# A change to a kernel

A Trainium2 kernel in Tile for eight cores. Each change is traced through the code before it is run; then its result is given, and at the end why.

## The inputs

From the reference program:

~~~python
D_MODEL = 2048
BATCH = 1
SEQ = 256
DEPTH = 1
CHUNK = 64
EPS = 1e-6
NEG_INF = -1e30
GMLP_BLOCK = 128
GMLP_GROUPS = 8
GMLP_WIDTH = 1024
GMLP_GROUP_DIM = GMLP_WIDTH // GMLP_GROUPS
ATT_HEADS = 16
ATT_HEAD_DIM = 64
ATT_WIDTH = ATT_HEADS * ATT_HEAD_DIM
LEFT_CHUNKS = 8
BAND = LEFT_CHUNKS + 1
MAX_REL = 256
N_BRANCH = 2
IN_COLS = 2 * GMLP_WIDTH + 3 * ATT_WIDTH + N_BRANCH * D_MODEL
N_GROUPS = 4
EXPERTS_PER_GROUP = 8
TOP_K = 2
D_EXPERT = 512
N_MOD = 6
kernel_name = 'hybrid_gmlp_bandattn_hmoe_adaln'
_drawn_inputs = setup_float32
def setup_float32(seed: int = 0) -> dict:
    key = jax.random.key(0)
    ks = jax.random.split(key, 24)
    f32 = jnp.float32
    L, D = DEPTH, D_MODEL
    def nrm(k, shape, scale):
        return jax.random.normal(k, shape, f32) * scale
    return {
        'x': nrm(ks[0], (BATCH, SEQ, D), 1.0),
        'c': nrm(ks[1], (BATCH, D), 1.0),
        'ada_w': nrm(ks[2], (L, D, N_MOD * D), 0.5 * D ** -0.5),
        'ada_b': nrm(ks[3], (L, N_MOD * D), 0.02),
        'norm1_g': 1.0 + nrm(ks[4], (L, D), 0.1),
        'w_in': nrm(ks[5], (L, D, IN_COLS), D ** -0.5),
        'gmlp_ln_g': 1.0 + nrm(ks[6], (L, GMLP_WIDTH), 0.1),
        'gmlp_ln_b': nrm(ks[7], (L, GMLP_WIDTH), 0.02),
        'gmlp_w_s': nrm(ks[8], (L, GMLP_GROUPS, GMLP_BLOCK, GMLP_BLOCK), GMLP_BLOCK ** -0.5),
        'gmlp_b_s': 1.0 + nrm(ks[9], (L, GMLP_GROUPS, GMLP_BLOCK), 0.1),
        'rel_bias': nrm(ks[10], (L, ATT_HEADS, 2 * MAX_REL + 1), 0.5),
        'w_branch_a': nrm(ks[11], (L, GMLP_WIDTH, D), GMLP_WIDTH ** -0.5),
        'w_branch_b': nrm(ks[12], (L, ATT_WIDTH, D), ATT_WIDTH ** -0.5),
        'w_out': nrm(ks[13], (L, D, D), D ** -0.5),
        'norm2_g': 1.0 + nrm(ks[14], (L, D), 0.1),
        'w_group': nrm(ks[15], (L, D, N_GROUPS), D ** -0.5),
        'w_expert': nrm(ks[16], (L, N_GROUPS, D, EXPERTS_PER_GROUP), D ** -0.5),
        'w1': nrm(ks[17], (L, N_GROUPS, EXPERTS_PER_GROUP, D, D_EXPERT), D ** -0.5),
        'w3': nrm(ks[18], (L, N_GROUPS, EXPERTS_PER_GROUP, D, D_EXPERT), D ** -0.5),
        'w2': nrm(ks[19], (L, N_GROUPS, EXPERTS_PER_GROUP, D_EXPERT, D), D_EXPERT ** -0.5),
        'final_g': 1.0 + nrm(ks[20], (D,), 0.1),
    }
def setup_float32(seed=0):
    import zlib
    import numpy as np
    out = dict(_drawn_inputs(seed))
    spreads = {}
    factors = {'ada_b': 2.756,
     'gmlp_ln_g': 4.019,
     'gmlp_ln_b': 30.306,
     'gmlp_b_s': 4.245,
     'rel_bias': 3.328}
    for name, (base, spread) in spreads.items():
        noise = np.random.default_rng([zlib.crc32(name.encode()), seed]).standard_normal(out[name].shape)
        drawn = base * np.exp(spread * noise) if base else spread * noise
        out[name] = jnp.asarray(drawn.astype(out[name].dtype))
    for name, factor in factors.items():
        out[name] = (out[name] * factor).astype(out[name].dtype)
    return out
def setup_inputs():
    return {k: jnp.asarray(v).astype(jnp.bfloat16) for k, v in setup_float32(0).items()}
~~~

## The kernel

This version passes the check below.

~~~python
import contextlib
import concourse.bass as bass
from concourse import mybir
from concourse.masks import make_identity
G = [list(range(8))]
F32 = mybir.dt.float32
BF = mybir.dt.bfloat16
ALU = mybir.AluOpType
AF = mybir.ActivationFunctionType
AX = mybir.AxisListType
EPS = 1e-6
DEPTH = 3
BUFS = 25
CAP = 128
NEG = -1e30
def input_shard_spec():
    ax = ("core_a", "core_b", "hbm")
    return {
        "c": (None, ax),
        "ada_w": (None, ax, None),
        "norm2_g": (None, ax),
        "gmlp_ln_g": (None, ax),
        "gmlp_ln_b": (None, ax),
        "gmlp_w_s": (None, ax, None, None),
        "gmlp_b_s": (None, ax, None),
        "rel_bias": (None, ax, None),
        "w_branch_a": (None, None, ax),
        "w_branch_b": (None, None, ax),
        "w_out": (None, None, ax),
        "w_group": (None, ax, None),
        "w_expert": (None, None, ax, None),
        "w1": (None, None, ax, None, None),
        "w3": (None, None, ax, None, None),
        "w2": (None, None, ax, None, None),
        "final_g": (ax,),
    }
class Stream:
    def __init__(self, tc, pool, bufs):
        self.tc, self.nc, self.pool, self.bufs = tc, tc.nc, pool, bufs
        self.srcs, self.tiles, self.used, self.gone, self.dmas = [], [], 0, set(), []
    def load(self, dst, src):
        d = self.nc.sync.dma_start(out=dst, in_=src)
        if len(self.dmas) >= DEPTH:
            self.tc.add_manual_dep(d.ins, self.dmas[-DEPTH].ins.name, mybir.DependencyInfo(mybir.DependencyClass.Sync, mybir.DependencyReason.DATA), reason="queue depth")
        self.dmas.append(d)
    def add(self, shape, src, cut=1):
        self.srcs.append((shape, src, cut))
        return len(self.srcs) - 1
    def pump(self):
        while len(self.tiles) < len(self.srcs) and len(self.tiles) < self.used + self.bufs:
            shape, src, cut = self.srcs[len(self.tiles)]
            t = self.pool.tile(shape, BF, name=f"w{len(self.tiles)}", tag="w")
            n = shape[1] // cut
            for i in range(cut):
                sl = slice(i * n, (i + 1) * n)
                self.load(t[:, sl], src[:, sl])
            self.tiles.append(t)
    def get(self, i):
        assert i < len(self.tiles), (i, len(self.tiles))
        return self.tiles[i]
    def done(self, i):
        self.gone.add(i)
        while self.used in self.gone:
            self.used += 1
        self.pump()
def kernel(tc, ins, outs):
    nc = tc.nc
    out = outs[0]
    pid = nc.sync.partition_id()
    pv = nc.vector.partition_id()
    V, A, P_, GP = nc.vector, nc.scalar, nc.tensor, nc.gpsimd
    ET = mybir.EngineType
    with contextlib.ExitStack() as st:
        wpool = st.enter_context(tc.tile_pool(name="w", bufs=BUFS))
        sb = st.enter_context(tc.tile_pool(name="sb", bufs=1))
        ps = st.enter_context(tc.tile_pool(name="ps", bufs=8, space=bass.MemoryType.PSUM))
        st.enter_context(tc.manual_schedule(engines={ET.SP, ET.PE, ET.DVE, ET.Activation}))
        def T(shape, dt=F32, name=None, bufs=1, tag=None):
            return sb.tile(shape, dt, name=name, tag=tag or name, bufs=bufs)
        def PS(shape, dt=F32, name="p"):
            return ps.tile(shape, dt, name=name, tag="ps")
        def xchg(dst, src, name, rearrange=None):
            with tc.collective(replica_groups=G, shared_outs=[dst], sems=1, stream=name) as cc:
                (recv,) = cc.sems
                kw = {"rearrange": "R p S f -> S p R f"} if rearrange else {"repeat": "R p f -> S p R f"}
                cc.remote_dma_broadcast_einops(dst, src, remote_sem=recv, **kw)
                cc.wait_inc(recv, 16, acquire=[dst])
        ws = Stream(tc, wpool, BUFS)
        x, ada, win = ins["x"], ins["ada_w"], ins["w_in"]
        xt = T([128, 2, 2048], BF, "xt", tag="b8", bufs=3)
        for tt in range(2):
            ws.load(xt[:, tt, :], x[0, tt * 128:(tt + 1) * 128, :])
        def adat(i):
            return ws.add([128, 2, 1024], ada[0, :, i * 1024:(i + 1) * 1024].rearrange("(k p) f -> p k f", p=128))
        def wcol(base):
            return ws.add([128, 16, 128], win[0, :, bass.ds(pid * 128 + base, 128)].rearrange("(k p) f -> p k f", p=128), 2)
        adaA = [adat(i) for i in range(4)]
        wv, wq, wk, wvb, wu = [wcol(b) for b in (1024, 2048, 3072, 4096, 0)]
        wgt = [ws.add([128, 8, 256], win[0, h * 1024:(h + 1) * 1024, bass.ds(pid * 256 + b, 256)].rearrange("(k p) f -> p k f", p=128))
               for b in (5120, 7168) for h in range(2)]
        wa = ws.add([128, 8, 256], ins["w_branch_a"][0].rearrange("(k p) f -> p k f", p=128))
        wb = ws.add([128, 8, 256], ins["w_branch_b"][0].rearrange("(k p) f -> p k f", p=128))
        wo = [ws.add([128, 8, 256], ins["w_out"][0, h * 1024:(h + 1) * 1024, :].rearrange("(k p) f -> p k f", p=128)) for h in range(2)]
        adaB = [adat(i) for i in range(4, 10)]
        adaC = [adat(i) for i in range(10, 12)]
        ew = []
        for g in range(4):
            w1t = [ws.add([128, 4, 512], ins["w1"][0, g, 0, h * 512:(h + 1) * 512, :].rearrange("(k p) f -> p k f", p=128)) for h in range(4)]
            w3t = [ws.add([128, 4, 512], ins["w3"][0, g, 0, h * 512:(h + 1) * 512, :].rearrange("(k p) f -> p k f", p=128)) for h in range(4)]
            w2t = [ws.add([128, 2048], ins["w2"][0, g, 0, h * 128:(h + 1) * 128, :]) for h in range(4)]
            ew.append((w1t, w3t, w2t))
        ws.pump()
        rows = T([116, 128], BF, "rows")
        crow = T([2, 128], BF, "crow")
        A.dma_start(out=crow[:], in_=ins["c"][0].rearrange("(n f) -> n f", f=128))
        A.dma_start(out=rows[0:96, :], in_=ins["ada_b"][0].rearrange("(n f) -> n f", f=128))
        A.dma_start(out=rows[96:112, :], in_=ins["norm1_g"][0].rearrange("(n f) -> n f", f=128))
        A.dma_start(out=rows[112:114, :], in_=ins["norm2_g"][0].rearrange("(n f) -> n f", f=128))
        idf = T([128, 128], F32, "idf")
        make_identity(nc, idf[:])
        mhalf = T([128, 2], F32, "mhalf")
        GP.memset(mhalf[:], -0.5)
        one1 = T([128, 1], F32, "one1")
        V.memset(one1[:], 1.0)
        wsrc = T([128, 512], BF, "wsrc")
        V.memset(wsrc[:], 0.0)
        onesb = T([128, 128], BF, "onesb")
        V.memset(onesb[:], 1.0)
        onesf = T([128, 128], F32, "onesf")
        V.memset(onesf[:], 1.0)
        idb = T([128, 128], BF, "idb")
        V.tensor_copy(idb[:], idf[:])
        dum = T([128, 1], F32, "dum")
        A.activation(dum[:], one1[:], AF.Gelu)
        def rsqrt(dst, src):
            GP.tensor_tensor(out=dst, in0=src, in1=mhalf[:], op=ALU.pow)
        def warm(n):
            p = PS([128, 512], F32, "warm")
            for _ in range(n):
                P_.matmul(p[:], lhsT=wsrc[:, 0:128], rhs=wsrc[:], start=True, stop=True)
        pcT = PS([128, 2], BF, "pcT")
        P_.transpose(pcT[:], crow[:], idb[0:2, 0:2])
        th = T([128, 2], F32, "th")
        A.activation(th[:], pcT[:], AF.Tanh, scale=0.5)
        ch = T([128, 2], F32, "ch")
        V.tensor_scalar(ch[:], pcT[:], 0.5, None, op0=ALU.mult)
        cs = T([128, 2], BF, "cs")
        V.scalar_tensor_tensor(cs[:], in0=th[:], scalar=1.0, in1=ch[:], op0=ALU.add, op1=ALU.mult)
        rp = PS([128, 116], BF, "rp")
        P_.transpose(rp[:], rows[:], idb[0:116, 0:116])
        vecs = T([128, 116], F32, "vecs")
        V.tensor_copy(vecs[:, 0:114], rp[:, 0:114])
        ab8 = T([128, 96], F32, "ab8")
        V.tensor_scalar(ab8[:], vecs[:, 0:96], 0.125, None, op0=ALU.mult)
        ss = T([128, 2], F32, "ss")
        scr = T([128, 2048], BF, "scr", tag="b4", bufs=5)
        scr1 = T([128, 2048], BF, "scr1", tag="b4", bufs=5)
        scr2 = T([128, 256], BF, "scr2")
        A.activation(scr[:], xt[:, 0, :], AF.Square, accum_out=ss[:, 0:1])
        V.scalar_tensor_tensor(scr1[:], in0=xt[:, 1, :], scalar=1.0, in1=xt[:, 1, :], op0=ALU.mult, op1=ALU.mult, accum_out=ss[:, 1:2])
        rin = T([128, 2], F32, "rin")
        V.tensor_scalar(rin[:], ss[:], 1.0 / 2048, EPS, op0=ALU.mult, op1=ALU.add)
        rstd1 = T([128, 2], F32, "rstd1")
        rsqrt(rstd1[:], rin[:])
        xn = T([128, 2, 2048], BF, "xn", tag="b8", bufs=3)
        for tt in range(2):
            V.tensor_scalar(xn[:, tt, :], xt[:, tt, :], rstd1[:, tt:tt + 1], None, op0=ALU.mult)
        xo = T([128, 2, 256], BF, "xo")
        V.tensor_copy(xo[:], xt[:, :, bass.ds(pv * 256, 256)])
        psA = PS([128, 32], F32, "psA")
        def mvA(i):
            w = ws.get(adaA[i])
            for j in range(8):
                m = i * 8 + j
                for k in range(2):
                    P_.matmul(psA[:, m:m + 1], lhsT=w[:, k, j * 128:(j + 1) * 128], rhs=cs[:, k:k + 1], start=k == 0, stop=k == 1)
            ws.done(adaA[i])
        hT0 = T([128, 16, 256], BF, "hT0", tag="b8", bufs=3)
        def xposes(q):
            tp = PS([128, 4, 256], BF, "tp")
            for j in range(4):
                for tt in range(2):
                    k = q * 4 + j
                    P_.transpose(tp[:, j, tt * 128:(tt + 1) * 128], xn[:, tt, k * 128:(k + 1) * 128], idb[:])
            if q % 2:
                A.copy(hT0[:, q * 4:q * 4 + 4, :], tp[:])
            else:
                V.tensor_copy(hT0[:, q * 4:q * 4 + 4, :], tp[:])
        mvA(0)
        mvA(1)
        mvA(2)
        xposes(0)
        xposes(1)
        mvA(3)
        mAs = T([128, 32], F32, "mAs")
        V.tensor_tensor(out=mAs[:], in0=psA[:], in1=ab8[:, 0:32], op=ALU.add)
        xposes(2)
        xposes(3)
        mAr = T([128, 8, 32], F32, "mAr")
        xchg(mAr[:], mAs[:], "modA")
        wsp = T([128, 128], BF, "wsp")
        GP.dma_start(out=wsp[:], in_=ins["gmlp_w_s"][0, 0])
        lng = T([128, 128], BF, "lng")
        GP.dma_start(out=lng[:], in_=ins["gmlp_ln_g"][0].partition_broadcast(128))
        lnb = T([128, 128], BF, "lnb")
        GP.dma_start(out=lnb[:], in_=ins["gmlp_ln_b"][0].partition_broadcast(128))
        H = T([128, 2, 2, 128], BF, "H")
        rb = ins["rel_bias"][0, 0:2, :]
        GP.dma_start(out=H[:], in_=bass.AP(rb.tensor, rb.offset + 129, [[1, 128], [513, 2], [128, 2], [1, 128]]))
        bsb = T([128, 128], BF, "bsb")
        GP.dma_start(out=bsb[:], in_=ins["gmlp_b_s"][0, 0].partition_broadcast(128))
        J = T([128, 128], BF, "J")
        GP.memset(J[:], 0.0)
        GP.affine_select(out=J[:], in_=J[:], compare_op=ALU.not_equal, fill=1.0, base=-127, pattern=[[1, 128]], channel_multiplier=1)
        U = T([128, 128], BF, "U")
        GP.memset(U[:], 1.0)
        GP.affine_select(out=U[:], in_=U[:], compare_op=ALU.is_gt, fill=0.0, base=0, pattern=[[1, 128]], channel_multiplier=-1)
        iot = T([128, 128], BF, "iot")
        GP.iota(iot[:], pattern=[[1, 128]], base=1, channel_multiplier=0, allow_small_or_imprecise_dtypes=True)
        warm(8)
        mA = T([128, 32], F32, "mA")
        V.tensor_reduce(out=mA[:], in_=mAr[:].rearrange("p r f -> p f r"), axis=AX.X, op=ALU.add)
        A1 = T([128, 16], F32, "A1")
        V.scalar_tensor_tensor(A1[:], in0=mA[:, 16:32], scalar=1.0, in1=vecs[:, 96:112], op0=ALU.add, op1=ALU.mult)
        hT = T([128, 16, 256], BF, "hT", tag="b8", bufs=3)
        for k in range(16):
            if k % 4 == 3:
                A.activation(hT[:, k, :], hT0[:, k, :], AF.Identity, bias=mA[:, k:k + 1], scale=A1[:, k:k + 1])
            else:
                V.tensor_scalar(hT[:, k, :], hT0[:, k, :], A1[:, k:k + 1], mA[:, k:k + 1], op0=ALU.mult, op1=ALU.add)
        def tokmajor(wi):
            w = ws.get(wi)
            p = PS([128, 2, 128], F32, "ptm")
            for tt in range(2):
                for k in range(16):
                    P_.matmul(p[:, tt, :], lhsT=hT[:, k, tt * 128:(tt + 1) * 128], rhs=w[:, k, :], start=k == 0, stop=k == 15)
            ws.done(wi)
            return p
        def chmajor(wi):
            w = ws.get(wi)
            p = PS([128, 256], F32, "pcm")
            for k in range(16):
                P_.matmul(p[:], lhsT=w[:, k, :], rhs=hT[:, k, :], start=k == 0, stop=k == 15)
            ws.done(wi)
            return p
        pv_ = tokmajor(wv)
        vg = T([128, 2, 128], F32, "vg")
        lst = T([128, 2, 2], F32, "lst")
        for tt in range(2):
            A.activation(vg[:, tt, :], pv_[:, tt, :], AF.Gelu, accum_out=lst[:, tt, 0:1])
            V.scalar_tensor_tensor(scr2[:, 0:128], in0=vg[:, tt, :], scalar=1.0, in1=vg[:, tt, :], op0=ALU.mult, op1=ALU.mult, accum_out=lst[:, tt, 1:2])
        A.activation(dum[:], one1[:], AF.Exp)
        lsr = T([128, 8, 4], F32, "lsr")
        xchg(lsr[:], lst[:].rearrange("p a b -> p (a b)"), "ln")
        V.memset(H[0:64, :, 0, 0:64], NEG)
        pq = chmajor(wq)
        qT = T([128, 256], BF, "qT")
        V.tensor_scalar(qT[:], pq[:], 0.125, None, op0=ALU.mult)
        pk = chmajor(wk)
        kT = T([128, 256], BF, "kT")
        V.tensor_copy(kT[:], pk[:])
        SC = []
        for h in range(2):
            hs = slice(h * 64, h * 64 + 64)
            sc = PS([128, 384], F32, "sc")
            for i, (q, kk, off) in enumerate(((0, 0, 0), (1, 0, 1), (1, 1, 0))):
                reg = sc[:, i * 128:(i + 1) * 128]
                P_.matmul(reg, lhsT=qT[hs, q * 128:(q + 1) * 128], rhs=kT[hs, kk * 128:(kk + 1) * 128], start=True, stop=False)
                P_.matmul(reg, lhsT=H[:, h, off, :], rhs=J[:], start=False, stop=True)
            SC.append(sc)
        nmx = T([128, 2, 2], F32, "nmx")
        sme = T([128, 2, 2], F32, "sme")
        pex = T([128, 2, 384], BF, "pex")
        prb = T([128, 2, 384], BF, "prb")
        QS = ((0, slice(0, 128)), (1, slice(128, 384)))
        for h in range(2):
            for qt, sl in QS:
                V.tensor_reduce(out=nmx[:, h, qt:qt + 1], in_=SC[h][:, sl], axis=AX.X, op=ALU.max, negate=True)
                A.activation(pex[:, h, sl], SC[h][:, sl], AF.Exp, bias=nmx[:, h, qt:qt + 1], accum_out=sme[:, h, qt:qt + 1])
        pvb = tokmajor(wvb)
        vb = T([128, 2, 128], BF, "vb")
        A.copy(vb[:], pvb[:])
        for h in range(2):
            V.reciprocal(sme[:, h, :], sme[:, h, :])
            for qt, sl in QS:
                V.tensor_scalar(prb[:, h, sl], pex[:, h, sl], sme[:, h, qt:qt + 1], None, op0=ALU.mult)
        ls = T([128, 2, 2], F32, "ls")
        V.tensor_reduce(out=ls[:].rearrange("p a b -> p (a b)"), in_=lsr[:].rearrange("p r f -> p f r"), axis=AX.X, op=ALU.add)
        V.tensor_scalar(ls[:], ls[:], 1.0 / 1024, None, op0=ALU.mult)
        mu2 = T([128, 2], F32, "mu2")
        V.tensor_tensor(out=mu2[:], in0=ls[:, :, 0], in1=ls[:, :, 0], op=ALU.mult)
        var = T([128, 2], F32, "var")
        V.scalar_tensor_tensor(var[:], in0=ls[:, :, 1], scalar=EPS, in1=mu2[:], op0=ALU.add, op1=ALU.subtract)
        V.tensor_scalar(var[:], var[:], EPS, None, op0=ALU.max)
        rstdl = T([128, 2], F32, "rstdl")
        rsqrt(rstdl[:], var[:])
        pT = T([128, 2, 3, 128], BF, "pT")
        for h in range(2):
            tpp = PS([128, 3, 128], BF, "tpp")
            for i in range(3):
                P_.transpose(tpp[:, i, :], prb[:, h, i * 128:(i + 1) * 128], idb[:])
            if h:
                A.copy(pT[:, h], tpp[:])
            else:
                V.tensor_copy(pT[:, h], tpp[:])
        vn = T([128, 2, 128], BF, "vn")
        vt = T([128, 2, 128], F32, "vt")
        for tt in range(2):
            V.tensor_scalar(vt[:, tt, :], vg[:, tt, :], ls[:, tt, 0:1], rstdl[:, tt:tt + 1], op0=ALU.subtract, op1=ALU.mult)
        GP.tensor_tensor(out=vt[:], in0=vt[:], in1=lng[:].unsqueeze(1).to_broadcast([128, 2, 128]), op=ALU.mult)
        GP.tensor_tensor(out=vn[:], in0=vt[:], in1=lnb[:].unsqueeze(1).to_broadcast([128, 2, 128]), op=ALU.add)
        pu = chmajor(wu)
        ug = T([128, 256], F32, "ug")
        A.activation(ug[:], pu[:], AF.Gelu)
        yb = T([128, 256], BF, "yb")
        py = PS([128, 256], F32, "py")
        for h in range(2):
            hs = slice(h * 64, h * 64 + 64)
            P_.matmul(py[hs, 0:128], lhsT=vb[:, 0, hs], rhs=pT[:, h, 0, :], start=True, stop=True)
            P_.matmul(py[hs, 128:256], lhsT=vb[:, 0, hs], rhs=pT[:, h, 1, :], start=True, stop=False)
            P_.matmul(py[hs, 128:256], lhsT=vb[:, 1, hs], rhs=pT[:, h, 2, :], start=False, stop=True)
        V.tensor_copy(yb[:], py[:])
        ybr = T([128, 8, 256], BF, "ybr", tag="b4", bufs=5)
        xchg(ybr[:], yb[:], "yb")
        wtp = PS([128, 128], BF, "wtp")
        P_.transpose(wtp[:], wsp[:], idb[:])
        WT = T([128, 128], BF, "WT")
        V.tensor_copy(WT[:], wtp[:])
        V.memset(WT[64:128, 0:64], 0.0)
        pm = PS([128, 2, 128], F32, "pm")
        for nb in range(2):
            P_.matmul(pm[:, nb, :], lhsT=vn[:, nb, :], rhs=WT[:], start=True, stop=True)
        ya = T([128, 256], BF, "ya")
        yt = T([128, 2, 128], F32, "yt")
        V.tensor_tensor(out=yt[:], in0=pm[:], in1=bsb[:].unsqueeze(1).to_broadcast([128, 2, 128]), op=ALU.add)
        V.tensor_tensor(out=ya[:], in0=yt[:].rearrange("p a b -> p (a b)"), in1=ug[:], op=ALU.mult)
        yar = T([128, 8, 256], BF, "yar", tag="b4", bufs=5)
        xchg(yar[:], ya[:], "ya")
        Wr = T([128, 2, 36], BF, "Wr")
        GP.dma_start(out=Wr[:, :, 0:4], in_=ins["w_group"][0].rearrange("(k p) f -> p k f", p=128))
        for g in range(4):
            GP.dma_start(out=Wr[:, :, 4 + 8 * g:12 + 8 * g], in_=ins["w_expert"][0, g].rearrange("(k p) f -> p k f", p=128))
        fgb = T([128, 256], BF, "fgb")
        GP.dma_start(out=fgb[:], in_=ins["final_g"][:].partition_broadcast(128))
        tg = T([128, 4, 256], F32, "tg", tag="b4", bufs=5)
        for gi in range(2):
            wA, wB = ws.get(wgt[gi * 2]), ws.get(wgt[gi * 2 + 1])
            pg = PS([128, 2, 256], F32, "pg")
            for dt in range(2):
                for k in range(16):
                    P_.matmul(pg[:, dt, :], lhsT=(wA, wB)[k // 8][:, k % 8, dt * 128:(dt + 1) * 128], rhs=hT[:, k, :], start=k == 0, stop=k == 15)
            A.activation(tg[:, gi * 2:gi * 2 + 2, :], pg[:], AF.Tanh, scale=0.5)
            ws.done(wgt[gi * 2])
            ws.done(wgt[gi * 2 + 1])
        def branch(w, yr, dt):
            p = PS([128, 256], F32, "pb")
            for k in range(8):
                P_.matmul(p[:], lhsT=w[:, k, dt * 128:(dt + 1) * 128], rhs=yr[:, k, :], start=k == 0, stop=k == 7)
            return p
        t1 = T([128, 2, 256], F32, "t1")
        t2 = T([128, 2, 256], F32, "t2")
        pre = T([128, 512], BF, "pre")
        for dt in range(2):
            p = branch(ws.get(wb), ybr, dt)
            V.scalar_tensor_tensor(t1[:, dt, :], in0=tg[:, 2 + dt, :], scalar=1.0, in1=p[:], op0=ALU.add, op1=ALU.mult)
        ws.done(wb)
        for dt in range(2):
            p = branch(ws.get(wa), yar, dt)
            V.scalar_tensor_tensor(t2[:, dt, :], in0=tg[:, dt, :], scalar=1.0, in1=p[:], op0=ALU.add, op1=ALU.mult)
            V.tensor_tensor(out=pre[:, dt * 256:(dt + 1) * 256], in0=t1[:, dt, :], in1=t2[:, dt, :], op=ALU.add)
        ws.done(wa)
        prer = T([128, 8, 512], BF, "prer", tag="b8", bufs=3)
        xchg(prer[:], pre[:], "pre")
        xoT = T([128, 2, 256], F32, "xoT")
        pxo = PS([128, 2, 256], BF, "pxo")
        for dt in range(2):
            for tt in range(2):
                P_.transpose(pxo[:, dt, tt * 128:(tt + 1) * 128], xo[:, tt, dt * 128:(dt + 1) * 128], idb[:])
        V.tensor_copy(xoT[:], pxo[:])
        def modB(tiles, m0, np_, name):
            pb_ = PS([128, 8, np_ * 2], F32, "ps" + name)
            for i, ti in enumerate(tiles):
                w = ws.get(ti)
                for j in range(8):
                    m = i * 8 + j
                    part, s, dt = m // 16, (m % 16) // 2, m % 2
                    for k in range(2):
                        P_.matmul(pb_[:, s, part * 2 + dt:part * 2 + dt + 1], lhsT=w[:, k, j * 128:(j + 1) * 128], rhs=cs[:, k:k + 1], start=k == 0, stop=k == 1)
                ws.done(ti)
            snd = T([128, 8, np_ * 2], F32, name + "s")
            V.tensor_tensor(out=snd[:].rearrange("p s (a t) -> p s a t", t=2), in0=pb_[:].rearrange("p s (a t) -> p s a t", t=2),
                            in1=ab8[:, m0:m0 + 16 * np_].rearrange("p (a s t) -> p s a t", s=8, t=2), op=ALU.add)
            rcv = T([128, 8, np_ * 2], F32, name + "r")
            xchg(rcv[:], snd[:], name, True)
            return rcv
        def modB2(rcv, np_, name):
            m = T([128, np_ * 2], F32, name)
            V.tensor_reduce(out=m[:], in_=rcv[:].rearrange("p r f -> p f r"), axis=AX.X, op=ALU.add)
            return m
        def wout(dt):
            p = PS([128, 256], F32, "po")
            for k in range(16):
                P_.matmul(p[:], lhsT=ws.get(wo[k // 8])[:, k % 8, dt * 128:(dt + 1) * 128],
                          rhs=prer[:, k // 2, (k % 2) * 256:(k % 2) * 256 + 256], start=k == 0, stop=k == 15)
            return p
        rB = modB(adaB, 32, 3, "mB")
        po = [wout(dt) for dt in range(2)]
        ws.done(wo[0])
        ws.done(wo[1])
        mB = modB2(rB, 3, "mB")
        g1h = T([128, 2], F32, "g1h")
        V.tensor_scalar(g1h[:], mB[:, 0:2], 0.5, None, op0=ALU.mult)
        A2 = T([128, 2], F32, "A2")
        V.scalar_tensor_tensor(A2[:], in0=mB[:, 4:6], scalar=1.0, in1=vecs[:, 112:114], op0=ALU.add, op1=ALU.mult)
        WrA = T([128, 2, 36], BF, "WrA")
        B2b = T([128, 2, 128], BF, "B2b")
        for dt in range(2):
            V.tensor_scalar(WrA[:, dt, :], Wr[:, dt, :], A2[:, dt:dt + 1], None, op0=ALU.mult)
            V.tensor_scalar(B2b[:, dt, :], onesf[:], mB[:, 2 + dt:3 + dt], None, op0=ALU.mult)
        lgs = T([128, 110], F32, "lgs")
        x2T = T([128, 2, 256], F32, "x2T")
        x2b = T([128, 2, 256], BF, "x2b")
        sq = T([128, 2, 256], BF, "sq")
        for dt in range(2):
            V.scalar_tensor_tensor(x2T[:, dt, :], in0=po[dt][:], scalar=g1h[:, dt:dt + 1], in1=xoT[:, dt, :], op0=ALU.mult, op1=ALU.add)
            A.copy(x2b[:, dt, :], x2T[:, dt, :])
            V.tensor_tensor(out=sq[:, dt, :], in0=x2T[:, dt, :], in1=x2T[:, dt, :], op=ALU.mult)
        pc = PS([128, 36], F32, "pc")
        for dt in range(2):
            P_.matmul(pc[:], lhsT=B2b[:, dt, :], rhs=Wr[:, dt, :], start=dt == 0, stop=dt == 1)
        A.copy(lgs[:, 74:110], pc[:])
        pl = PS([128, 2, 37], F32, "pl")
        for tt in range(2):
            for dt in range(2):
                P_.matmul(pl[:, tt, 0:36], lhsT=x2b[:, dt, tt * 128:(tt + 1) * 128], rhs=WrA[:, dt, :], start=dt == 0, stop=dt == 1)
            for dt in range(2):
                P_.matmul(pl[:, tt, 36:37], lhsT=sq[:, dt, tt * 128:(tt + 1) * 128], rhs=onesb[:, 0:1], start=dt == 0, stop=dt == 1)
        V.tensor_copy(lgs[:, 0:74], pl[:].rearrange("p a b -> p (a b)"))
        lgr = T([128, 8, 110], F32, "lgr")
        xchg(lgr[:], lgs[:], "lg")
        px2 = PS([128, 2, 256], F32, "px2")
        for tt in range(2):
            for dt in range(2):
                P_.transpose(px2[:, tt, dt * 128:(dt + 1) * 128], x2T[:, dt, tt * 128:(tt + 1) * 128], idf[:])
        x2 = T([128, 2, 256], F32, "x2")
        A.copy(x2[:], px2[:])
        A.activation(dum[:], one1[:], AF.Exp)
        rC = modB(adaC, 80, 1, "mC")
        warm(8)
        lg = T([128, 110], F32, "lg")
        V.tensor_reduce(out=lg[:], in_=lgr[:].rearrange("p r f -> p f r"), axis=AX.X, op=ALU.add)
        lgv = lg[:, 0:74].rearrange("p (t f) -> p t f", t=2)
        rin2 = T([128, 2], F32, "rin2")
        V.tensor_scalar(rin2[:], lgv[:, :, 36], 1.0 / 2048, EPS, op0=ALU.mult, op1=ALU.add)
        rstd2 = T([128, 2], F32, "rstd2")
        rsqrt(rstd2[:], rin2[:])
        L = T([128, 2, 36], F32, "L")
        xs = T([128, 2, 256], BF, "xs")
        for tt in range(2):
            V.scalar_tensor_tensor(L[:, tt, :], in0=lgv[:, tt, 0:36], scalar=rstd2[:, tt:tt + 1], in1=lg[:, 74:110], op0=ALU.mult, op1=ALU.add)
            A.activation(xs[:, tt, :], x2[:, tt, :], AF.Copy, scale=rstd2[:, tt:tt + 1])
        gmx = T([128, 2, 1], F32, "gmx")
        V.tensor_reduce(out=gmx[:], in_=L[:, :, 0:4], axis=AX.X, op=ALU.max)
        pen = T([128, 2, 4], F32, "pen")
        V.tensor_tensor(out=pen[:], in0=L[:, :, 0:4], in1=gmx[:].to_broadcast([128, 2, 4]), op=ALU.is_ge)
        V.tensor_scalar(pen[:], pen[:], 1.0, 1e30, op0=ALU.subtract, op1=ALU.mult)
        em = T([128, 2, 4, 8], F32, "em")
        V.tensor_tensor(out=em[:], in0=L[:, :, 4:36].rearrange("p t (g e) -> p t g e", g=4), in1=pen[:].unsqueeze(3).to_broadcast([128, 2, 4, 8]), op=ALU.add)
        top = T([128, 2, 8], F32, "top")
        emf = em[:].rearrange("p t g e -> p t (g e)")
        for tt in range(2):
            V.max(out=top[:, tt, :], in_=emf[:, tt, :])
        sel = T([128, 2, 32], F32, "sel")
        V.tensor_tensor(out=sel[:], in0=emf, in1=top[:, :, 1:2].to_broadcast([128, 2, 32]), op=ALU.is_ge)
        selR = T([128, 2, 8], BF, "selR")
        V.tensor_reduce(out=selR[:], in_=sel[:].rearrange("p t (g e) -> p t e g", g=4), axis=AX.X, op=ALU.max)
        pp = PS([128, 16], F32, "pp")
        selRf = selR[:].rearrange("p t e -> p (t e)")
        P_.matmul(pp[:, 0:8], lhsT=U[:], rhs=selRf[:, 0:8], start=True, stop=True)
        P_.matmul(pp[:, 8:16], lhsT=U[:], rhs=selRf[:, 8:16], start=True, stop=False)
        P_.matmul(pp[:, 8:16], lhsT=onesb[:], rhs=selRf[:, 0:8], start=False, stop=True)
        pn = PS([128, 8], F32, "pn")
        P_.matmul(pn[:], lhsT=onesb[:], rhs=selRf[:, 0:8], start=True, stop=False)
        P_.matmul(pn[:], lhsT=onesb[:], rhs=selRf[:, 8:16], start=False, stop=True)
        posm = T([128, 16], F32, "posm")
        V.scalar_tensor_tensor(posm[:], in0=pp[:], scalar=1.0, in1=selRf, op0=ALU.add, op1=ALU.mult)
        Pm = T([128, 2, 8, 128], BF, "Pm", tag="b4", bufs=5)
        for hf in range(2):
            for tt in range(2):
                for r in range(hf * 4, hf * 4 + 4):
                    V.tensor_scalar(Pm[:, tt, r, :], iot[:], posm[:, tt * 8 + r:tt * 8 + r + 1], None, op0=ALU.is_equal)
        xd = T([128, 8, 2, 128], BF, "xd", tag="b4", bufs=5)
        for hf in range(2):
            for dt in range(2):
                p = PS([128, 4, 128], F32, "pd")
                for tt in range(2):
                    P_.matmul(p[:].rearrange("p a b -> p (a b)"), lhsT=xs[:, tt, dt * 128:(dt + 1) * 128],
                              rhs=Pm[:, tt, hf * 4:hf * 4 + 4, :].rearrange("p a b -> p (a b)"), start=tt == 0, stop=tt == 1)
                if dt:
                    A.activation(xd[:, hf * 4:hf * 4 + 4, dt, :], p[:], AF.Identity, bias=mB[:, 2 + dt:3 + dt], scale=A2[:, dt:dt + 1])
                else:
                    V.tensor_scalar(xd[:, hf * 4:hf * 4 + 4, dt, :], p[:], A2[:, dt:dt + 1], mB[:, 2 + dt:3 + dt], op0=ALU.mult, op1=ALU.add)
        XT = T([128, 8, 256], BF, "XT", tag="b4", bufs=5)
        xchg(XT[:], xd[:].rearrange("p s a b -> p s (a b)"), "xd", True)
        most = T([128, 1], F32, "most")
        V.tensor_reduce(out=most[:], in_=pn[:], axis=AX.X, op=ALU.max)
        mosti = T([128, 1], mybir.dt.int32, "mosti")
        V.tensor_copy(mosti[:], most[:])
        mC = modB2(rC, 1, "mC")
        def gate2(name):
            dg = T([128, 2, 128], F32, "dg" + name)
            g = T([128, 256], F32, "g2b" + name)
            p = PS([128, 256], F32, "pg2")
            for dt in range(2):
                V.tensor_scalar(dg[:, dt, :], idf[:], mC[:, dt:dt + 1], None, op0=ALU.mult)
                P_.matmul(p[:, dt * 128:(dt + 1) * 128], lhsT=onesf[:], rhs=dg[:, dt, :], start=True, stop=True)
            V.tensor_copy(g[:], p[:])
            return g
        E = T([128, 2, 36], F32, "E")
        V.tensor_tensor(out=E[:, :, 0:32], in0=emf, in1=top[:, :, 0:1].to_broadcast([128, 2, 32]), op=ALU.subtract)
        V.tensor_tensor(out=E[:, :, 32:36], in0=L[:, :, 0:4], in1=gmx[:].to_broadcast([128, 2, 4]), op=ALU.subtract)
        A.activation(E[:], E[:], AF.Exp)
        A.activation(dum[:], one1[:], AF.Silu)
        den = T([128, 2, 2], F32, "den")
        V.tensor_reduce(out=den[:, :, 1:2], in_=E[:, :, 32:36], axis=AX.X, op=ALU.add)
        V.tensor_tensor(out=E[:, :, 0:32], in0=E[:, :, 0:32], in1=sel[:], op=ALU.mult)
        V.tensor_reduce(out=den[:, :, 0:1], in_=E[:, :, 0:32], axis=AX.X, op=ALU.add)
        wgt_ = T([128, 2, 1], F32, "wgt_")
        V.tensor_tensor(out=wgt_[:], in0=den[:, :, 0:1], in1=den[:, :, 1:2], op=ALU.mult)
        V.reciprocal(wgt_[:], wgt_[:])
        cmb = T([128, 2, 32], F32, "cmb")
        V.tensor_tensor(out=cmb[:], in0=E[:, :, 0:32], in1=wgt_[:].to_broadcast([128, 2, 32]), op=ALU.mult)
        cmo = T([128, 2, 4, 1], BF, "cmo")
        V.tensor_copy(cmo[:], cmb[:].rearrange("p t (g e) -> p t g e", g=4)[:, :, :, bass.ds(pv, 1)])
        Po = T([128, 2, 1, 128], BF, "Po")
        V.tensor_copy(Po[:], Pm[:, :, bass.ds(pv, 1), :])
        def spill():
            room = [T([128, 2, 2048], BF, f"room{i}", tag="b8", bufs=3) for i in range(3)]
            def W(i, n):
                return room[i // 2][:, i % 2, :].rearrange("p (a b) -> p a b", a=n)
            wi = 0
            io2 = T([128, 128], F32, "io2")
            GP.iota(io2[:], pattern=[[1, 128]], base=CAP + 1, channel_multiplier=0, allow_small_or_imprecise_dtypes=True)
            Pm2 = W(0, 16).rearrange("p (t r) f -> p t r f", t=2)
            for tt in range(2):
                for r in range(8):
                    V.tensor_scalar(Pm2[:, tt, r, :], io2[:], posm[:, tt * 8 + r:tt * 8 + r + 1], None, op0=ALU.is_equal)
            xd2 = W(1, 16).rearrange("p (r t) f -> p r t f", r=8)
            for hf in range(2):
                for dt in range(2):
                    p = PS([128, 4, 128], F32, "pd2")
                    for tt in range(2):
                        P_.matmul(p[:].rearrange("p a b -> p (a b)"), lhsT=xs[:, tt, dt * 128:(dt + 1) * 128],
                                  rhs=Pm2[:, tt, hf * 4:hf * 4 + 4, :].rearrange("p a b -> p (a b)"), start=tt == 0, stop=tt == 1)
                    V.tensor_scalar(xd2[:, hf * 4:hf * 4 + 4, dt, :], p[:], A2[:, dt:dt + 1], mB[:, 2 + dt:3 + dt], op0=ALU.mult, op1=ALU.add)
            XT2 = W(2, 8)
            xchg(XT2, xd2.rearrange("p s a b -> p s (a b)"), "xd2", True)
            Po2 = T([128, 2, 1, 128], BF, "Po2")
            V.tensor_copy(Po2[:], Pm2[:, :, bass.ds(pv, 1), :])
            pcw2 = PS([128, 4], F32, "pcw2")
            for tt in range(2):
                P_.matmul(pcw2[:], lhsT=Po2[:, tt, 0, :], rhs=cmo[:, tt, :, 0], start=tt == 0, stop=tt == 1)
            cw2 = T([128, 4], F32, "cw2")
            V.tensor_copy(cw2[:], pcw2[:])
            PT2 = W(3, 16).rearrange("p (r t) f -> p r t f", r=8)
            for q in range(2):
                tp2 = PS([128, 4, 2, 128], BF, "tp3")
                for r in range(4):
                    for tt in range(2):
                        P_.transpose(tp2[:, r, tt, :], Pm2[:, tt, q * 4 + r, :], idb[:])
                V.tensor_copy(PT2[:, q * 4:q * 4 + 4], tp2[:])
            Y2 = [PS([128, 512], F32, f"Z{n}") for n in range(4)]
            for g in range(4):
                pu2 = []
                for w in ("w1", "w3"):
                    p = PS([128, 512], F32, "up2")
                    for h in range(4):
                        t = W(4 + wi % 2, 4)
                        wi += 1
                        GP.dma_start(out=t, in_=ins[w][0, g, 0, h * 512:(h + 1) * 512, :].rearrange("(k p) f -> p k f", p=128))
                        for j in range(4):
                            k = h * 4 + j
                            P_.matmul(p[:], lhsT=XT2[:, k // 2, (k % 2) * 128:(k % 2) * 128 + 128], rhs=t[:, j, :], start=k == 0, stop=k == 15)
                    pu2.append(p)
                sa2 = T([128, 512], F32, "sa", bufs=2)
                A.activation(sa2[:], pu2[0][:], AF.Silu)
                act2 = T([128, 512], BF, "act", bufs=2)
                V.scalar_tensor_tensor(act2[:], in0=pu2[1][:], scalar=cw2[:, g:g + 1], in1=sa2[:], op0=ALU.mult, op1=ALU.mult)
                tpa = PS([128, 4, 128], BF, "tpa2")
                for j in range(4):
                    P_.transpose(tpa[:, j, :], act2[:, j * 128:(j + 1) * 128], idb[:])
                aT2 = T([128, 4, 128], BF, "aT", bufs=2)
                V.tensor_copy(aT2[:], tpa[:])
                for k in range(4):
                    t = W(4 + wi % 2, 1)[:, 0, :]
                    wi += 1
                    GP.dma_start(out=t, in_=ins["w2"][0, g, 0, k * 128:(k + 1) * 128, :])
                    for n in range(4):
                        P_.matmul(Y2[n][:], lhsT=aT2[:, k, :], rhs=t[:, n * 512:(n + 1) * 512], start=g == 0 and k == 0, stop=g == 3 and k == 3)
            ysd2 = W(1, 8)
            for n in range(4):
                V.tensor_copy(ysd2[:, 2 * n:2 * n + 2, :].rearrange("p a b -> p (a b)"), Y2[n][:])
            yrv2 = W(2, 8)
            xchg(yrv2, ysd2, "y2", True)
            g2 = gate2("s")
            z2 = T([128, 256], F32, "z2")
            for tt in range(2):
                pz2 = PS([128, 256], F32, "pz2")
                for r in range(8):
                    P_.matmul(pz2[:], lhsT=PT2[:, r, tt, :], rhs=yrv2[:, r, :], start=r == 0, stop=r == 7)
                V.tensor_tensor(out=z2[:], in0=pz2[:], in1=g2[:], op=ALU.mult)
                V.tensor_tensor(out=x2[:, tt, :], in0=x2[:, tt, :], in1=z2[:], op=ALU.add)
        full = nc.values_load(mosti[0:1, 0:1], min_val=0, max_val=256)
        with tc.If(full > CAP):
            spill()
        warm(4)
        Y = [PS([128, 512], F32, f"Y{n}") for n in range(4)]
        for g in range(4):
            w1t, w3t, w2t = ew[g]
            def up(wt, name):
                p = PS([128, 512], F32, name)
                for k in range(16):
                    P_.matmul(p[:], lhsT=XT[:, k // 2, (k % 2) * 128:(k % 2) * 128 + 128], rhs=ws.get(wt[k // 4])[:, k % 4, :], start=k == 0, stop=k == 15)
                    if k % 4 == 3:
                        ws.done(wt[k // 4])
                return p
            pa1 = up(w1t, "pa1")
            sa = T([128, 512], F32, "sa", bufs=2)
            A.activation(sa[:], pa1[:], AF.Silu)
            if g == 0:
                pcw = PS([128, 4], F32, "pcw")
                for tt in range(2):
                    P_.matmul(pcw[:], lhsT=Po[:, tt, 0, :], rhs=cmo[:, tt, :, 0], start=tt == 0, stop=tt == 1)
                cw = T([128, 4], F32, "cw")
                V.tensor_copy(cw[:], pcw[:])
                PT = T([128, 8, 2, 128], BF, "PT", tag="b4", bufs=5)
                for q in range(2):
                    tp2 = PS([128, 4, 2, 128], BF, "tp2")
                    for r in range(4):
                        for tt in range(2):
                            P_.transpose(tp2[:, r, tt, :], Pm[:, tt, q * 4 + r, :], idb[:])
                    V.tensor_copy(PT[:, q * 4:q * 4 + 4], tp2[:])
                g2b = gate2("")
            act = T([128, 512], BF, "act", bufs=2)
            aT = T([128, 4, 128], BF, "aT", bufs=2)
            def flip(hf):
                tpa = PS([128, 2, 128], BF, "tpa")
                for j in range(2):
                    P_.transpose(tpa[:, j, :], act[:, hf * 256 + j * 128:hf * 256 + (j + 1) * 128], idb[:])
                A.copy(aT[:, hf * 2:hf * 2 + 2, :], tpa[:])
            def down(k):
                w = ws.get(w2t[k])
                for n in range(4):
                    P_.matmul(Y[n][:], lhsT=aT[:, k, :], rhs=w[:, n * 512:(n + 1) * 512], start=g == 0 and k == 0, stop=g == 3 and k == 3)
                ws.done(w2t[k])
            for hf in range(2):
                sl = slice(hf * 256, hf * 256 + 256)
                pb1 = PS([128, 256], F32, "pb1")
                for k in range(16):
                    if hf and k == 9:
                        flip(0)
                    P_.matmul(pb1[:], lhsT=XT[:, k // 2, (k % 2) * 128:(k % 2) * 128 + 128], rhs=ws.get(w3t[k // 4])[:, k % 4, sl], start=k == 0, stop=k == 15)
                V.scalar_tensor_tensor(act[:, sl], in0=pb1[:], scalar=cw[:, g:g + 1], in1=sa[:, sl], op0=ALU.mult, op1=ALU.mult)
            for w in w3t:
                ws.done(w)
            down(0)
            flip(1)
            for k in range(1, 4):
                down(k)
        ysd = T([128, 8, 256], BF, "ysd", tag="b4", bufs=5)
        for n in range(4):
            (V.tensor_copy if n % 2 else A.copy)(ysd[:, 2 * n:2 * n + 2, :].rearrange("p a b -> p (a b)"), Y[n][:])
        warm(8)
        yrv = T([128, 8, 256], BF, "yrv", tag="b4", bufs=5)
        xchg(yrv[:], ysd[:], "y", True)
        x3 = T([128, 2, 256], F32, "x3")
        ot = T([128, 2, 8, 256], BF, "ot", tag="b8", bufs=3)
        FR = []
        for tt in range(2):
            pz = PS([128, 256], F32, "pz")
            for r in range(8):
                P_.matmul(pz[:], lhsT=PT[:, r, tt, :], rhs=yrv[:, r, :], start=r == 0, stop=r == 7)
            fin = T([128, 129], F32, f"fin{tt}")
            V.tensor_tensor(out=x3[:, tt, :], in0=pz[:], in1=g2b[:], op=ALU.mult)
            V.tensor_tensor(out=x3[:, tt, :], in0=x3[:, tt, :], in1=x2[:, tt, :], op=ALU.add)
            A.activation(scr2[:], x3[:, tt, :], AF.Square, accum_out=fin[:, 128:129])
            V.tensor_tensor(out=fin[:, 0:128].bitcast(BF), in0=x3[:, tt, :], in1=fgb[:], op=ALU.mult)
            finr = T([128, 8, 129], F32, f"finr{tt}", tag="b8", bufs=3)
            xchg(finr[:], fin[:], f"fin{tt}")
            FR.append(finr)
        for tt in range(2):
            finr = FR[tt]
            sf = T([128, 2], F32, f"sf{tt}")
            V.tensor_reduce(out=sf[:, 0:1], in_=finr[:, :, 128:129].rearrange("p r f -> p f r"), axis=AX.X, op=ALU.add)
            V.tensor_scalar(sf[:, 0:1], sf[:, 0:1], 1.0 / 2048, EPS, op0=ALU.mult, op1=ALU.add)
            GP.tensor_tensor(out=sf[:, 1:2], in0=sf[:, 0:1], in1=mhalf[:, 0:1], op=ALU.pow)
            V.tensor_scalar(ot[:, tt], finr[:, :, 0:128].bitcast(BF), sf[:, 1:2], None, op0=ALU.mult)
            nc.sync.dma_start(out=out[0, tt * 128:(tt + 1) * 128, :], in_=ot[:, tt].rearrange("p r f -> p (r f)"))
~~~

## The check

Each version is built for the chip and then run in the instruction-level simulator with its race detector on. The run must end, and the outputs must be finite and agree with the reference within bounds. A version can fail by a data race, a semaphore race, a deadlock, NaN or inf, wrong values, a read of memory that it has not written, or a refusal by the build. The simulator fills memory that was never written with NaN and refuses most reads of bytes that still belong to an earlier tile. Tile gives a tile its slot at its first write; tiles of one tag take their slots in the order in which the code first writes them, while other ready work may be reordered; a deadlock over slots is found when the kernel is built. The race detector takes semaphore waits and drains, with what follows from them, as order. Queue order serves between TensorE's matmuls and transposes, except in the row-tile case below; on another engine it does not order a compute instruction's write after an earlier compute instruction's read, whatever the distance. It also counts as data races, when nothing orders them, two engines on one PSUM bank and 32-partition quadrant, reads included; two matmuls from different row tiles of one tiling mode into one bank and quadrant; and two Pool instructions in which different Q7 cores both read or both write the same 16 partitions, the cores being counted from each operand's start partition. A wait on an engine's compute instruction covers its earlier compute instructions. Most reads of SBUF or PSUM bytes last written under another tensor's name are refused, padding included.

## Change 1, to the kernel above

~~~diff
--- before.py
+++ after.py
@@ -2,6 +2,7 @@
 import concourse.bass as bass
 from concourse import mybir
 from concourse.masks import make_identity
+from concourse.replica_groups import CoreAddress, get_dma_mask_from_physical, logical_to_physical_core_id
 G = [list(range(8))]
 F32 = mybir.dt.float32
 BF = mybir.dt.bfloat16
@@ -85,6 +86,23 @@
                 kw = {"rearrange": "R p S f -> S p R f"} if rearrange else {"repeat": "R p f -> S p R f"}
                 cc.remote_dma_broadcast_einops(dst, src, remote_sem=recv, **kw)
                 cc.wait_inc(recv, 16, acquire=[dst])
+        def to_rank0(dst, src, name):
+            A.copy(dst[:, 0], src[:])
+            with tc.collective(replica_groups=G, shared_outs=[dst[:]], sems=1, stream=name) as cc:
+                (recv,) = cc.sems
+                for arm in tc.SwitchCoreId([ET.Pool], n=128):
+                    r = arm.logical % 8
+                    base = arm.logical - r
+                    phys = [logical_to_physical_core_id(base + i, arm.node_id_4) for i in range(8)]
+                    if r:
+                        to = CoreAddress.from_physical(phys[0])
+                        cc.remote_dma(dst[:, r], src[:], remote_sem=recv, pid=to.pnc, routing_id=to.rid,
+                                      dma_engine_mask=get_dma_mask_from_physical(phys[r], phys[0]))
+                    else:
+                        cc.wait_entry_barrier(synchronizes=[dst[:]])
+                        cc.wait_entry_barrier(synchronizes=[dst[:]])
+                        inc = sum(get_dma_mask_from_physical(phys[i], phys[0]).bit_count() for i in range(1, 8))
+                        cc.wait_inc(recv, inc, acquire=[dst[:]])
         ws = Stream(tc, wpool, BUFS)
         x, ada, win = ins["x"], ins["ada_w"], ins["w_in"]
         xt = T([128, 2, 2048], BF, "xt", tag="b8", bufs=3)
@@ -614,6 +632,9 @@
         with tc.If(full > CAP):
             spill()
         warm(4)
+        FR = [T([128, 8, 129], F32, f"finr{tt}", tag="b8", bufs=3) for tt in range(2)]
+        for finr in FR:
+            GP.memset(finr[:], 0.0)
         Y = [PS([128, 512], F32, f"Y{n}") for n in range(4)]
         for g in range(4):
             w1t, w3t, w2t = ew[g]
@@ -675,7 +696,6 @@
         xchg(yrv[:], ysd[:], "y", True)
         x3 = T([128, 2, 256], F32, "x3")
         ot = T([128, 2, 8, 256], BF, "ot", tag="b8", bufs=3)
-        FR = []
         for tt in range(2):
             pz = PS([128, 256], F32, "pz")
             for r in range(8):
@@ -685,9 +705,8 @@
             V.tensor_tensor(out=x3[:, tt, :], in0=x3[:, tt, :], in1=x2[:, tt, :], op=ALU.add)
             A.activation(scr2[:], x3[:, tt, :], AF.Square, accum_out=fin[:, 128:129])
             V.tensor_tensor(out=fin[:, 0:128].bitcast(BF), in0=x3[:, tt, :], in1=fgb[:], op=ALU.mult)
-            finr = T([128, 8, 129], F32, f"finr{tt}", tag="b8", bufs=3)
-            xchg(finr[:], fin[:], f"fin{tt}")
-            FR.append(finr)
+            finr = FR[tt]
+            to_rank0(finr, fin, f"fin{tt}")
         for tt in range(2):
             finr = FR[tt]
             sf = T([128, 2], F32, f"sf{tt}")
~~~

### Trace

1. The diff, hunk by hunk.
- The import adds `CoreAddress`, `get_dma_mask_from_physical` and `logical_to_physical_core_id`.
- `to_rank0` is new. It has an ACT copy into `dst[:, 0]`, a collective with one semaphore `recv`, and a Pool switch of 128 arms.
- After `warm(4)`, `finr0` and `finr1` (tag `b8`, [128, 8, 129] F32) are created and zeroed by Pool.
- `FR = []` goes.
- In the final loop, the tile creation and `xchg(finr[:], fin[:], ...)` become `to_rank0(finr, fin, ...)`.

2. Slots of tag `b8`, three of them. First writes run `xt`, `xn`, `hT0`, `hT`, `prer`, then `room0..2` in the `If`, then `finr0`, `finr1`, `ot`. Do the earlier memsets claim a slot too soon? `hT` takes the slot of `xt`, whose last reader is the copy into `xo`. `prer` takes that of `xn`, whose last readers are `xposes`. The rooms take the slots of `hT0`, `hT` and `prer`; the last reads of these are the `hT` build, the gate matmuls and `wout`, all in the code before the `If`. The two `finr` tiles and `ot` then follow the three rooms, whose readers all sit inside `spill`. The expert loop writes no `b8` tile, so holding two slots through it blocks nothing. The order among the last three was already `finr0`, `finr1`, `ot`, because `ot` is first written only in the last loop. No slot cycle forms.

3. Sizes. A `finr` row is 8 × 129 × 4 = 4128 bytes, and the tag's slot stays at `ot`'s 8192. No tag or tile is added, so SBUF does not grow.

4. Legality of the new compute. `GP.memset(finr[:], 0.0)` is Pool on SBUF. `A.copy(dst[:, 0], src[:])` reads and writes [128, 129] F32 in SBUF. Neither touches PSUM. The two memsets start at partition 0, so each Q7 core keeps its own 16 partitions in both.

5. Does the ACT copy damage packed bits? `fin[:, 0:128]` holds 256 bf16 values viewed as F32, and ScalarE computes in FP32. A word whose high bf16 is a finite normal is a normal fp32, which a copy returns unchanged. A high half of zero gives an fp32 subnormal; flushing it would lose only the low partner in that rare case on one rank's columns. A NaN pattern needs a nonfinite high half, which finite data do not give. Column 128, the sum of squares, is an ordinary number.

6. Who writes each row of `finr` before its first read? On rank 0, row 0 comes from `A.copy` and rows 1 to 7 from `cc.remote_dma(dst[:, r], src[:], ...)` on ranks 1, 4 and 7 alike. On rank 4, row 0 holds its own data, and rows 1 to 7 stay zero from the memset. So no core reads unwritten bytes, and the sum on rank 4 is finite and positive after `EPS`, which keeps the `pow` finite.

7. Is the result still right? On rank 0, source rank r lands in `dst[:, r]`, the same index as `"R p f -> S p R f"`, and `out` is written from all eight rows. Ranks 1 to 7 still run the final `nc.sync.dma_start(out=...)`, but with their own data in the first 256 columns and zeros beyond. If every core's `out` were compared, that would be wrong values. The lines that say which core's output is taken are not printed. The explicit zero fill keeps those unused outputs finite, consistent with core 0 being the one taken, but does not prove it.

8. Semaphore count. In `xchg` a receiver waits for 16. In the new function, each sender uses a mask from `phys[r]` to `phys[0]`, and rank 0 waits for the sum of `bit_count()` over exactly those seven masks. Sender i = 1, a middle one i = 4 and the last i = 7 each use the same argument pair as the receiver's sum. With at most 16 engines per mask, the sum is at most 112. Could a subset of increments meet the wait? The target is the whole total, so it needs all seven. `fin0` and `fin1` have separate collective contexts and stream names. How `remote_dma` turns mask bits into increments lies in unseen lines.

9. Can a peer's row land before rank 0's memset or ACT copy? Both precede the collective in the code, and the collective names `shared_outs=[dst[:]]`; rank 0's readiness for it has to follow earlier writers of `dst`. The sender arm shows no explicit entry wait. `xchg` has none either before its remote operation, so the send itself must carry one if the interface is consistent; that code is not printed. No unguarded access can be established from these lines.

10. Rank 0 calls `cc.wait_entry_barrier(synchronizes=[dst[:]])` twice. Could the second wait for something no one sends? The number of ready signals that each call takes is in unseen code, and the Trainium skill does not say. This is the least readable place: a second full barrier would hang, while a two-part entry protocol would need both calls. The repetition alone fixes neither.

11. Pool order across cores. Rank 0 stops in the `fin0` arm until `recv` reaches its total. Ranks 1 to 7 send `fin0`, then reach `fin1`; no printed line makes their `fin0` send wait for rank 0's `fin1`. The compute between the two is on PE, DVE and ACT, and the `pow` on Pool comes after both. That gives no cycle in the printed dependencies.

12. Waits that left with `xchg`. Its `wait_inc(recv, 16, acquire=[dst])` ordered arrivals before the `tensor_reduce` of `finr`. Rank 0's arm has `cc.wait_inc(recv, inc, acquire=[dst[:]])` in its place. On the other ranks nothing arrives; the DVE reads need only the local memset and ACT copy, which Tile tracks. `fin0` and `fin1` have separate names and are not rewritten after their sends, so a late source read meets no writer.

13. Weighing. No certain fault follows. The riskiest new access is the remote write to `dst[:, r]` on rank 0, closed towards the reader by `cc.wait_inc(recv, inc, acquire=[dst[:]])`. The remaining doubts are a hang at the doubled entry wait and wrong values if all cores' outputs count; both rest on unseen lines. The forecast is a pass, with moderate confidence.

Verdict before the run: it passes the check (chance of passing: 64 in 100).

### Result

The version passed the check.

## Why change 1 passed

A near version read memory that it had not written, or went out of bounds:

~~~text
concourse.bass_interp.WorkerFailure: Worker process crashed during simulation: 3 (exit code 1), 5 (exit code 1), 6 (exit code 1), 7 (exit code 1), 8 (exit code 1)
Worker 3 raised RuntimeError: Attempt to read data for sbuf tensor finr0_2008 (id: 230) accessed memory that's potentially conflicting with
- prer_768 (line 80, id: 114)
(The other workers' errors are in this exception's `raised`, and on stderr.)
~~~

From that version to this one:

~~~diff
--- before.py
+++ after.py
@@ -100,4 +100,5 @@
                                       dma_engine_mask=get_dma_mask_from_physical(phys[r], phys[0]))
                     else:
+                        cc.wait_entry_barrier(synchronizes=[dst[:]])
                         cc.wait_entry_barrier(synchronizes=[dst[:]])
                         inc = sum(get_dma_mask_from_physical(phys[i], phys[0]).bit_count() for i in range(1, 8))
@@ -632,4 +633,7 @@
             spill()
         warm(4)
+        FR = [T([128, 8, 129], F32, f"finr{tt}", tag="b8", bufs=3) for tt in range(2)]
+        for finr in FR:
+            GP.memset(finr[:], 0.0)
         Y = [PS([128, 512], F32, f"Y{n}") for n in range(4)]
         for g in range(4):
@@ -693,5 +697,4 @@
         x3 = T([128, 2, 256], F32, "x3")
         ot = T([128, 2, 8, 256], BF, "ot", tag="b8", bufs=3)
-        FR = []
         for tt in range(2):
             pz = PS([128, 256], F32, "pz")
@@ -703,7 +706,6 @@
             A.activation(scr2[:], x3[:, tt, :], AF.Square, accum_out=fin[:, 128:129])
             V.tensor_tensor(out=fin[:, 0:128].bitcast(BF), in0=x3[:, tt, :], in1=fgb[:], op=ALU.mult)
-            finr = T([128, 8, 129], F32, f"finr{tt}", tag="b8", bufs=3)
+            finr = FR[tt]
             to_rank0(finr, fin, f"fin{tt}")
-            FR.append(finr)
         for tt in range(2):
             finr = FR[tt]
~~~

The change could most easily have broken on ranks 1 to 7. There `to_rank0` writes only row 0 of the receive tile, by `A.copy(dst[:, 0], src[:])`. Rows 1 to 7 are filled in rank 0's tile alone, by the other ranks' `cc.remote_dma(dst[:, r], ...)`. Yet every core runs `V.tensor_reduce` over `finr[:, :, 128:129]` and `V.tensor_scalar` over `finr[:, :, 0:128]`, all eight rows.

The line that keeps it right is `GP.memset(finr[:], 0.0)`: it writes all 8 × 129 × 4 = 4128 bytes per partition under the tile's own name before those reads.

The near version created `finr` in the last loop without that fill; its other difference, one `cc.wait_entry_barrier` call instead of two, sits in rank 0's arm alone. Its message names a read of `finr0_2008` meeting `prer_768`: rows 1 to 7 still held bytes of an earlier `b8` tile. The message gives the tile pair but not the reading instruction; likely it is the `tensor_reduce`, the first read.

The deciding rule comes from the check and the message: most reads of bytes last written under another tensor's name are refused. In the kernel before the change, `xchg` filled all eight rows on every core.

On rank 0, reads after the switch wait through `acquire=[dst[:]]` for the whole total of the seven masks. No run on the chip is shown.

The trace in hindsight. The forecast was right, and step 6 decided it: rows 1 to 7 "stay zero from the memset".

Step 11 is false in "Rank 0 stops in the `fin0` arm until `recv` reaches its total": `cc.wait_inc` by default executes nothing and holds no engine; later accesses to `dst` wait.

Step 12 is false in "need only the local memset and ACT copy": after the join a reader waits for the largest total over the arms, to which the join pads ranks 1 to 7.

Steps 7, 9 and 10 rested on left-out lines. In the simulator the pass settles their doubts: no hang, no race reported, outputs accepted. It does not show whether both barrier calls are needed.

To carry over. When an all-to-all exchange becomes a gather to one core, check on every other core who writes each row that the shared code after it still reads.
